# A change to a kernel

A Trainium2 kernel in raw Bass. Each change is traced through the code before it is run; then its result is given, and at the end why.

## The inputs

From the reference program:

~~~python
D_MODEL = 1024
BATCH = 1
SEQ = 256
DEPTH = 2
N_A_LAYERS = DEPTH // 2
N_B_LAYERS = DEPTH - N_A_LAYERS
RMS_EPS = 1e-6
GATED_NORM_EPS = 1e-5
SSM_EXPAND = 2
SSM_D_INNER = SSM_EXPAND * D_MODEL
SSM_HEAD_DIM = 64
SSM_N_HEADS = SSM_D_INNER // SSM_HEAD_DIM
SSM_N_GROUPS = 8
SSM_D_STATE = 128
SSM_CONV = 4
SSM_CHUNK = 128
SSM_CONV_DIM = SSM_D_INNER + 2 * SSM_N_GROUPS * SSM_D_STATE
SSM_IN_DIM = SSM_D_INNER + SSM_CONV_DIM + SSM_N_HEADS
ATT_PATTERNS = ((128, 1), (512, 4), (2048, 16))
ATT_N_GROUPS = len(ATT_PATTERNS)
ATT_HEAD_DIM = 128
ATT_HEADS_PER_GROUP = 8
ATT_KV_HEADS_PER_GROUP = 2
ATT_Q_DIM = ATT_N_GROUPS * ATT_HEADS_PER_GROUP * ATT_HEAD_DIM
ATT_KV_DIM = ATT_N_GROUPS * ATT_KV_HEADS_PER_GROUP * ATT_HEAD_DIM
ATT_OUT_DIM = ATT_HEADS_PER_GROUP * ATT_HEAD_DIM
ROPE_DIM = ATT_HEAD_DIM // 4
ROPE_THETA = 500000.0
FFN_DIM = 2816
FFN_CONV = 3
CHUNK = 64
RET_HEADS = 4
RET_QK_DIM = 256
RET_V_DIM = 512
RET_QK_W = RET_HEADS * RET_QK_DIM
def setup_inputs(seed=0):
    out = dict(first_inputs(seed))
    for name, value in second_inputs(seed + 1).items():
        if name != "x":
            out[name + "_2"] = value
    return out
def setup_inputs(seed=0):
    import zlib
    import numpy as np
    out = dict(_drawn_inputs(seed))
    spreads = {}
    factors = {'ssm_conv_b': 2.733,
     'ssm_d': 5.885,
     'ssm_norm': 3.941,
     'kv_norm': 8.0,
     'b_norm': 8.0,
     'ffn_norm': 3.376,
     'b_gate_2': 8.0,
     'ret_gn_g_2': 6.129,
     'conv_ln_g_2': 5.001,
     'conv_ln_b_2': 5.593,
     'b_conv_out_2': 3.33,
     'norm_xattn_g_2': 8.0,
     'norm_mem_g_2': 8.0,
     'norm_ffn_g_2': 2.776,
     'ffn_dw_b_2': 4.089,
     'norm_final_g_2': 2.842}
    for name, (base, spread) in spreads.items():
        noise = np.random.default_rng([zlib.crc32(name.encode()), seed]).standard_normal(out[name].shape)
        drawn = base * np.exp(spread * noise) if base else spread * noise
        out[name] = __import__('jax').numpy.asarray(drawn.astype(out[name].dtype))
    for name, factor in factors.items():
        out[name] = (out[name] * factor).astype(out[name].dtype)
    return out
~~~

## The kernel

This version passes the check below. Parts that the changes do not touch are left out, as marked.

~~~python
from contextlib import ExitStack, contextmanager
import numpy as np
import concourse.bass as bass
import concourse.mybir as mybir
F32 = mybir.dt.float32
F32R = mybir.dt.float32r
I32 = mybir.dt.int32
ACT = mybir.ActivationFunctionType
ALU = mybir.AluOpType
AX_X = mybir.AxisListType.X
P = 128
T = 256
TT = T // P
D = 1024
DC = D // P
# ... lines 16 to 18 left out
GROUPS_S = 8
SSM_TAPS = 4
FFN = 2816
FC = FFN // P
FFN_TAPS = 3
# ... lines 24 to 37 left out
HALF_TURN = float(np.nextafter(np.float32(np.pi), np.float32(0)))
WIDE = 2048
NARROW = (FC // 2) * P
RAW = 5
HI = 3
# ... lines 43 to 48 stand in the diff
    s += [("up_a", "feat", DC, FC, 0), ("down", "pair", FC // 2, 16, DC)]
    s += [("att_k", "feat", DC, 3, 0), ("att_v", "tok", DC, 3, DC), ("att_q", "feat", DC, 12, 2 * DC)]
    s += [("att_o", "feat", DC, 4, 0)]
    s += [("up_a", "feat", DC, FC, 0), ("down", "pair", FC // 2, 16, DC)]
    for _ in range(LAYERS2):
# ... lines 54 to 58 left out
        s += [("up_b", "feat", DC, FC, 0), ("down", "pair", FC // 2, 16, DC)]
    return s
class Seg:
    def __init__(self, name, kind, nk, units, chunk0, base, at):
        self.name, self.kind, self.nk, self.units, self.chunk0 = name, kind, nk, units, chunk0
        self.base, self.at = base, at
        self.size = NARROW if kind == "pair" else WIDE
def plan():
    segs, base, rows = [], 0, {WIDE: 0, NARROW: 0}
    for name, kind, nk, units, chunk0 in segments():
        s = Seg(name, kind, nk, units, chunk0, base, 0)
        s.at = rows[s.size]
# ... lines 71 to 75 left out
    for s in segs:
        s.peel = s.units
        n, first = 0, s.base + s.peel
# ... lines 79 to 94 left out
    at, where = 0, {}
# ... lines 96 to 99 left out
class Engine:
    def __init__(self, eng, order=None):
        self.eng, self.order = eng, order
        self.seen, self.turn, self.steps = {}, None, {}
    def value(self, sem, more=0):
        n = self.seen.get(sem, 0) + more
        return n if self.turn is None else self.turn * self.steps.get(sem, 0) + n
    def wait(self, sem, n=1):
        self.seen[sem] = self.seen.get(sem, 0) + n
        self.eng.wait_ge(sem, self.value(sem))
    def passed(self, sem, n):
        self.seen[sem] = self.seen.get(sem, 0) + n
    def mark(self, ins):
        self.seen[self.order] = self.seen.get(self.order, 0) + 1
        ins.then_inc(self.order, 1)
# ... lines 115 to 117 left out
    def loop(self, turns, steps):
        before = dict(self.seen)
# ... lines 120 to 122 left out
        self.turn, self.steps = None, {}
        for sem, n in self.seen.items():
            grown = n - before.get(sem, 0)
            assert grown == steps.get(sem, 0), (sem, grown, steps.get(sem))
            self.seen[sem] = before.get(sem, 0) + turns * grown
    def sweep(self, seg, body, steps=None):
        for u in range(seg.peel):
            body(u, u)
        first = seg.peel
# ... lines 132 to 138 left out
def build(nc, dram):
# ... lines 140 to 144 left out
    with ExitStack() as ctx:
# ... lines 146 to 149 left out
        def sem(name):
            return ctx.enter_context(nc.semaphore(name))
# ... lines 152 to 156 left out
        in_both = sb("in_both", [P, IN_CHUNKS, 2, T], F32R)
        in_hi, in_lo = in_both[:, :, 0], in_both[:, :, 1]
# ... lines 159 to 171 left out
        def view(at, *shape):
            n = int(np.prod(shape))
            assert at + n <= ARENA, (at, n, ARENA)
            v = arena[:, at:at + n]
            names = "abcd"[:len(shape)]
            if len(shape) > 1:
                v = v.rearrange(f"p ({' '.join(names)}) -> p {' '.join(names)}",
                                **{k: s for k, s in zip(names[1:], shape[1:])})
            return v
# ... lines 181 to 194 left out
        xw = view(10688, 4, HEAD_S)
        b_tok = view(10944, P)
        seg_m = [view(at, TT, 4, P) for at in (11072, 12096)]
        prev = view(13120, T)
        e_off = [view(at, T) for at in (13376, 13632, 9568)]
# ... lines 200 to 205 stand in the diff
        a_p = [view(9216, ATT_G * P), view(9600, ATT_G * T)]
        a_pt = view(10368, 2, 3 * ATT_G, P)
        rope_t = [view(at, 2, T)[0:2 * ROPE] for at in (9216, 9728, 10240, 12672)]
        a_s = [view(13184, ATT_G * P), view(13568, ATT_G * T)]
        qk = view(0, RH, 4, T)
        ret_y = view(0, 16, T)
        rv_tok = view(4096, TT, RH * RV)
        gate = view(4096, 16, T)
# ... lines 214 to 239 left out
        acc = [bank(f"acc{i}") for i in range(4)]
# ... lines 241 to 244 left out
        unit_done = sem("unit_done")
        acc_free = sem("acc_free")
# ... lines 247 to 249 left out
        v_order, a_order, p_order = sem("v_order"), sem("a_order"), sem("p_order")
# ... lines 251 to 257 left out
        early_v = sem("early_v")
# ... lines 259 to 261 left out
        inh_ready = sem("inh_ready")
        in_ready = sem("in_ready")
        hid_ready = sem("hid_ready")
        gin_ready = sem("gin_ready")
        conv_ready = sem("conv_ready")
        silu_ready = sem("silu_ready")
# ... lines 268 to 311 left out
        rs_v = sem("rs_v")
        ro_mm = sem("ro_mm")
        ro_a = sem("ro_a")
        v_mid = sem("v_mid")
        rstd_a = sem("rstd_a")
# ... lines 317 to 322 stand in the diff
        ln_v = sem("ln_v")
        ln_a = sem("ln_a")
        lnv_mm = sem("lnv_mm")
        lns_a = sem("lns_a")
        lnn_v = sem("lnn_v")
# ... lines 328 to 338 left out
        def walk():
            left = list(segs)
            def take(name):
                s = left.pop(0)
                assert s.name == name, (s.name, name)
                return s
            take.base = lambda: left[0].base
            take.next = lambda: left[0]
            return take
        n = NORM_PIECES
        pieces = [("norm", n), ("groups", GROUPS_S), ("norm", n), ("hid", FC)]
        pieces += [("norms", 2 * n), ("heads", ATT_H), ("norm", n), ("hid", FC)]
        pieces += LAYERS2 * [("norm", n), ("ret", 8), ("memory", n), ("conv", 2), ("mix", 4), ("xheads", XH),
                             ("norm", n), ("hid", FC)]
        piece, made, count = {}, {}, {"all": 0, "vector": 0, "pool": 0}
        for name, n in pieces:
            maker = "pool" if name in ("groups", "hid", "ret", "mix") else "vector"
            piece.setdefault(name, []).append(count["all"])
            made.setdefault(name, []).append(count[maker])
            count["all"] += n
# ... lines 359 to 364 stand in the diff
            return [acc[g % 4][:, m * T:(m + 1) * T] for m in range(2)]
        def scaled_units(nth):
            return EARLY * (nth + 1 - (nth > 4) - (nth > 7))
        def unit_bank(seg, j):
            return acc[(seg.base + j) % (2 if seg.name == "att_q" else 4)]
        def slots(first, n):
            at = first % IN_CHUNKS
            return slice(at, at + n)
        def wide_banks(g):
            first = g - g % 2
            return [acc[(first + m) % 4][:] for m in range(2)]
        def wcol(name, off=0):
            return cols[:, bass.ds(off + col[name], 1)]
# ... lines 378 to 381 left out
        def stages(*first_stack, second):
            for stage in first_stack:
                stage()
            for l in range(LAYERS2):
                for stage in second(l):
# ... lines 387 to 394 left out
        def _(sp):
# ... lines 396 to 426 left out
            def load(seg):
                src = dram["wide"] if seg.size == WIDE else dram["narrow"]
                def body(u, j):
# ... lines 430 to 434 left out
                    sp.wait_ge(unit_done, u + (seg.base - RAW + 1))
# ... lines 436 to 447 left out
            for s in segs:
# ... lines 449 to 454 left out
                if s.name == "gates":
                    sp.wait_ge(gin_ready, made["ret"][layer] + 8)
# ... lines 457 to 463 left out
        def _(pe):
            E = Engine(pe)
            take = walk()
            mm, transpose = nc.tensor.matmul, nc.tensor.transpose
            def parts(name, nth, n, each, low, per=1, first=0):
                high, made_low = piece[name][nth] + first, made[name][nth] + first
                return [(range(each * p, each * (p + 1)), high + per * (p + 1), low, made_low + per * (p + 1)) for p in range(n)]
            def units(name, second_half=None, after=None, needs=None, bank=None, within=None, early=None, early_at=0, stats=None, wide_tail=False):
                seg = take(name)
                wide = seg.kind == "tok_pair"
                nk, tiles = seg.nk, (2 if seg.kind in ("feat", "tok") or wide else 1)
                pair = seg.kind == "pair"
                halves = pair or wide
                def body(u, j):
# ... lines 478 to 481 left out
                    if pair and j % 2:
                        pe.wait_ge(gin_ready, second_half - 3)
                    if pair and j % 2 == 0:
                        pe.wait_ge(acc_free, u + (seg.base - 3))
                    if bank is not None:
                        pe.wait_ge(acc_free, u + seg.base)
# ... lines 488 to 493 stand in the diff
                    if seg.name == "att_q" and j >= 2:
                        pe.wait_ge(acc_free, g - 1)
                    own = acc[(seg.base + j // 2 % 2) % 4] if pair else unit_bank(seg, j) if bank is None else bank
                    outs = wide_banks(g) if wide else [own[:, m * T:(m + 1) * T] for m in range(tiles)]
                    def product(m, k, w, moving, start=False, stop=False):
                        first = early_at if early is not None and j < EARLY else seg.chunk0
                        if seg.name == "ssm_out" and k >= 14:
                            first -= 22
                        c = (first + k + (nk * (j % 2) if halves else 0)) % IN_CHUNKS
                        at = slice(m * P, (m + 1) * P)
# ... lines 504 to 510 stand in the diff
                                first = seg.chunk0 - (22 if seg.name == "ssm_out" and k >= 14 else 0)
                                c = first + k + (nk * (j % 2) if pair else 0)
                                ins = mm(own[:], hi[:, k, :], in_both[:, c].rearrange("p a l -> p (a l)"),
                                         start=k == 0 and begins, stop=k == nk - 1 and ends)
                            return ins
                        if begins and not ends:
                            both_parts(range(nk))
                        elif begins:
                            both_parts(range(1))
                        for k in range(nk):
                            if pair and j % 2 and k == nk - 3:
                                pe.wait_ge(gin_ready, second_half)
                            last = product(0, k, lo, in_hi)
                        if ends:
                            last = both_parts(range(1 if begins else 0, nk))
                    elif early == -1 and j == 0:
                        for m in range(tiles):
                            for k in range(nk):
                                if m == 0:
                                    if k == 0:
                                        pe.wait_ge(half_hi, 1)
                                    if k == nk // 2:
# ... lines 533 to 548 left out
                    elif early is not None and j < EARLY:
                        for m in range(tiles):
# ... lines 551 to 561 left out
                            if j == 1 and m == 0 and early == -1:
                                pe.wait_ge(sq_sum, 1)
                                mm(pA[:, 0:T], ones[:], sq[:, 0, :], start=True, stop=True).then_inc(ssum_ready, 1)
# ... lines 565 to 568 left out
                    elif needs and j == (0 if early is None else EARLY):
                        for m in range(tiles):
                            for chunks, high, _, _ in needs:
                                if m == 0:
                                    pe.wait_ge(inh_ready, high)
# ... lines 574 to 581 left out
                    else:
                        for m in range(tiles):
                            for k in range(nk):
                                if pair and j % 2 and k == nk - 3:
                                    pe.wait_ge(gin_ready, second_half)
# ... lines 587 to 591 left out
                    last.then_inc(unit_done, 1)
                    if after:
                        after(u, j)
                def groups(u, pieces):
# ... lines 596 to 600 left out
                    hi, lo = (w[:].rearrange("p (k n) -> p k n", k=nk) for w in weights(g))
                    for ready, signal in ((0, 1), (2, 3)):
                        for piece_of in pieces:
                            pe.wait_ge(inh_ready if ready == 0 else piece_of[2], piece_of[signal])
# ... lines 605 to 612 left out
                    if pieces[-1][0][-1] == nk - 1:
                        last.then_inc(unit_done, 1)
                return seg, body, groups
            def some_chunks(seg, u, ks, back, high, low, low_sem=in_ready):
# ... lines 617 to 621 left out
                hi, lo = (w[:].rearrange("p (k n) -> p k n", k=DC) for w in weights(g))
                pe.wait_ge(inh_ready, high)
# ... lines 624 to 631 left out
                if ks[-1] == DC - 1:
                    last.then_inc(unit_done, 1)
            def project(name, second_half=None, after=None, needs=None, **early):
                seg, body, _ = units(name, second_half, after, needs, **early)
                if seg.kind == "pair":
                    pe.wait_ge(acc_free, seg.base - 2)
                E.sweep(seg, body)
                return seg
            def norm_stats():
                E.wait(sum_ready, 1 + DC)
                mm(pA[:, 0:T], ones[:], ssum, start=True, stop=True).then_inc(ssum_ready, 1)
            def two_norm_stats():
                E.wait(sum_ready, 1 + DC)
                pe.wait_ge(twice_ready, 1)
                mm(pA[:, T:2 * T], ones[:], ssum2, start=True, stop=True)
                mm(pA[:, 0:T], ones[:], ssum, start=True, stop=True).then_inc(ssum_ready, 1)
            def ssd_first(g):
                pe.wait_ge(silu_ready, 2 * g + 2)
# ... lines 650 to 660 left out
            def ssd_second(g):
# ... lines 662 to 665 left out
                mm(pD[:, 0:T], b_tok, xw, start=True, stop=True).then_inc(st_mm, 1)
# ... lines 667 to 993 left out
        def _(dve):
            E = Engine(dve, v_order)
            take = walk()
            tt, ts, stt = nc.vector.tensor_tensor, nc.vector.tensor_scalar, nc.vector.scalar_tensor_tensor
            recip = nc.vector.reciprocal
            def split(u, seg, j):
                g = seg.base + j
                if isinstance(u, int) and g >= total:
                    return
                n = sizes[g]
                dve.wait_ge(hi_ready, u + (seg.base + 1))
                tt(w_lo[g % RAW][:, 0:n], raw[g % RAW][:, 0:n], w_hi[g % HI][:, 0:n], ALU.subtract).then_inc(lo_ready, 1)
            def scale_unit(seg, nth, u):
                dve.wait_ge(unit_done, seg.base + u + 1)
                bank = acc[(seg.base + u) % 4][:].rearrange("p (m l) -> p m l", m=2)
                tt(bank, bank, rstd[:].unsqueeze(1).broadcast_to([P, 2, T]), ALU.mult).then_inc(early_v, 1)
            def project(name, first=None, second=None, steps=None, last_first=False, between=False, nth=None, behind=0, at=6):
                seg = take(name)
                def body(u, j):
                    banks = banks_of(seg.base + j)
                    fixed = isinstance(u, int)
                    late = nth is not None and fixed and u < max(2, behind)
                    ahead = between or last_first and fixed and u == seg.units - 1
                    mine = not late and seg.base + j + 2 not in elsewhere
                    if mine and not ahead:
                        split(u + 2, seg, j + 2)
                    if nth is not None and fixed and u < EARLY:
                        if u >= 2 and not behind:
                            scale_unit(seg, nth, u)
                        dve.wait_ge(early_v, scaled_units(nth) + u + 1)
                    if first:
                        dve.wait_ge(unit_done, u + (seg.base + 1))
                        first(u, j, banks)
                    if late and behind:
                        if u == 1:
                            scale_unit(seg, nth, 2)
                        if u < 3:
                            split(u + 4, seg, j + 4)
                        elif u in (4, 5):
                            split(u + 3, seg, j + 3)
                        elif u == at:
                            split(9, seg, 9)
                    if mine and ahead:
                        split(u + 2, seg, j + 2)
                    if second:
                        second(u, j, banks)
                E.sweep(seg, body, steps)
                return seg
# ... lines 1042 to 1064 left out
            def residual(name, nth=None, gain=None, at=0, twice=False, beside=None, final=False):
# ... lines 1066 to 1107 left out
                def first(u, j, banks):
                    if kind == "pair":
                        if j % 2:
                            m = u // 2 if isinstance(u, int) else E.turn * 2 + j // 2
                            c = x[:, bass.ds(m, 1), :]
                            out = acc[(seg_base + j // 2 % 2) % 4]
                            added(c, out, side_by_side(name, j, last + 1)).then_inc(acc_free, 2)
                    elif kind == "deep":
                        c = x[:, bass.ds(u, 1), :]
                        added(c, acc[(seg_base + u) % 4], side_by_side(name, j, last + 1)).then_inc(acc_free, 1)
# ... lines 1118 to 1122 left out
                def second(u, j, banks):
                    if beside:
                        beside(u, j, banks)
                    if not (isinstance(u, int) and u == last):
                        sums_of(u, j)
# ... lines 1128 to 1142 left out
            def residual_pairs(name, nth, gain, at):
# ... lines 1144 to 1146 left out
                def add(u):
                    dve.wait_ge(unit_done, seg.base + u + 1)
                    bank = acc[(seg.base + u) % 4]
                    for m in range(2):
                        c = x[:, 2 * u + m, :]
                        ins = tt(c, bank[:, m * T:(m + 1) * T], c, ALU.add)
# ... lines 1153 to 1192 left out
            def scaled(name, src, r, out, signal, chunks=range(DC)):
                for c in chunks:
                    column = two_gain[:, c:c + 1] if name is None else wcol(name, c)
                    ins = stt(out=out[:, c, :], in0=src[:, c, :], scalar=column, in1=r[:], op0=ALU.mult, op1=ALU.mult)
# ... lines 1197 to 1216 left out
            def conv4(u):
# ... lines 1218 to 1220 left out
                for late in range(1, SSM_TAPS):
                    for m in range(2):
# ... lines 1223 to 1226 left out
                        ins = stt(out=o, in0=banks[m][:, 0:T - late], scalar=w, in1=o, op0=ALU.mult, op1=ALU.add)
# ... lines 1228 to 1283 left out
            def ssd_gate(g):
                dve.wait_ge(silu_ready, 17 + g)
                dve.wait_ge(y_ready, g + 1)
                y = xbc[:, 2 * g:2 * g + 2, :]
                tt(y, y, acc[g % 4][:].rearrange("p (c l) -> p c l", c=2), ALU.mult).then_inc(acc_free, 1)
# ... lines 1289 to 1295 left out
            def group_scaled(batch):
                y = xbc[:, 0:16]
                for i in range(4):
                    g = 4 * batch + i
                    dve.wait_ge(back_mm, g - g % 2 + 2)
                    for c in range(2):
                        ins = stt(out=y[:, 2 * g + c, :], in0=y[:, 2 * g + c, :], scalar=wcol("ssm_norm", 2 * g + c),
                                  in1=(pA, pB)[i // 2][:, i % 2 * T:(i % 2 + 1) * T], op0=ALU.mult, op1=ALU.mult)
                        E.mark(ins) if c == 0 else ins.then_inc(scaled_v, 1)
            def mamba():
# ... lines 1306 to 1314 left out
                for i in range(DC // 2):
                    dve.wait_ge(x_in[i], 16)
                    for c in (2 * i, 2 * i + 1):
                        ts(in_hi[:, DC + c, :], x[:, c, :], wcol("a_norm", c), None, ALU.mult).then_inc(early_hi, 1)
# ... lines 1319 to 1405 left out
                dve.wait_ge(inh_ready, piece["groups"][0] + GROUPS_S)
                tt(in_lo[:, 0:2, :], xbc[:, 14:16, :], in_hi[:, 0:2, :], ALU.subtract).then_inc(group_low, 1)
# ... lines 1408 to 1410 left out
            def taps3(out, bank, w, bias, last_to):
                def step(n):
                    if n == 0:
                        E.mark(ts(out, bank, w(2), None, ALU.mult) if bias is None else ts(out, bank, w(2), bias, ALU.mult, ALU.add))
                        return
                    o = out[:, n:T]
                    ins = stt(out=o, in0=bank[:, 0:T - n], scalar=w(2 - n), in1=o, op0=ALU.mult, op1=ALU.add)
                    E.mark(ins) if n == 1 else ins.then_inc(last_to, 1)
                return step
            def ffn_a(layer):
                def run():
                    nth = 2 * layer
# ... lines 1423 to 1425 left out
                    def first(u, j, banks):
                        r = j % 2
                        dve.wait_ge(gin_ready, u + (hid0 - 1))
                        a = taps3(f_g[:, r, :], banks[0], lambda t: wcol(conv, u * FFN_TAPS + t), None, conv_ready)
                        b = taps3(f_v[:, r, :], banks[1], lambda t: wcol(conv, u * FFN_TAPS + (FC * FFN_TAPS + t)), None, acc_free)
                        for n in range(FFN_TAPS):
                            if n:
                                E.settle(1)
                            a(n)
                            if n:
                                E.settle(2 - n)
                            b(n)
                    project(name, first, steps={v_order: 4}, nth=nth, behind=8)
                    E.passed(silu_ready, FC)
                    E.passed(inh_ready, FC)
# ... lines 1441 to 1443 left out
                    residual("down", nth + 1, "kv_norm", 0, twice=layer == 1, beside=angles if layer else memory_norm)
                    if layer:
                        stt(out=ssum2, in0=ssum, scalar=wcol("eps_rms"), in1=ssum2, op0=ALU.mult, op1=ALU.add
                            ).then_inc(twice_ready, 1)
                return run
            def ffn_b(l):
# ... lines 1450 to 1467 stand in the diff
                    else:
                        residual("down", final=True)
                return run
            def att_max(h, t):
                n = 2 * h + t
# ... lines 1473 to 1476 left out
                for i, b in enumerate(banks):
                    w = b.shape[-1]
                    ins = tt(a_s[t][:, at:at + w], b, att_masks[t][:, at:at + w], ALU.add)
                    at += w
                    E.mark(ins) if i < len(banks) - 1 else ins.then_inc(sc_read, 1)
# ... lines 1482 to 1487 left out
            def att_low(h):
                dve.wait_ge(inh_ready, piece["heads"][0] + h + 1)
                tt(in_lo[:, h, :], turn_z[:, 0:T], in_hi[:, h, :], ALU.subtract).then_inc(in_ready, 1)
# ... lines 1491 to 1498 left out
            def attention():
# ... lines 1500 to 1502 left out
                def queries(u, j, banks):
                    if j == 0:
                        dve.wait_ge(in_ready, made["norms"][0] + NORM_PIECES)
# ... lines 1506 to 1582 left out
            def glu(u, j, banks):
                E.wait(silu_ready)
                tt(c_pad[:, bass.ds(u, 1), CTAPS - 1:], banks[0].unsqueeze(1), glu_s[:, j % 2].unsqueeze(1), ALU.mult
                   ).then_inc(acc_free, 1)
            def conv_tap(l, tap, between=None):
                for c in range(DC):
# ... lines 1589 to 1595 left out
                    if isinstance(tap, int) and tap == 0:
                        ins = ts(cvo[:, c, :], src, w, wcol(f"dw_b{l}", c), ALU.mult, ALU.add)
                    else:
                        ins = stt(out=cvo[:, c, :], in0=src, scalar=w, in1=cvo[:, c, :], op0=ALU.mult, op1=ALU.add)
                    E.mark(ins) if c < DC - 1 else ins.then_inc(dw_v, 1)
# ... lines 1601 to 1610 left out
            def ret_gate(l, u):
# ... lines 1612 to 1614 left out
                for c in range(2):
                    ins = stt(out=ret_y[:, 2 * u + c, :], in0=pB[:, c * T:(c + 1) * T], scalar=wcol(f"ret_gain{l}", 2 * u + c),
                              in1=ret_s[:, u % 2, c, :], op0=ALU.mult, op1=ALU.mult)
                    E.mark(ins) if c == 0 else ins.then_inc(gated_v, 1)
            def ret_gated(l, u, banks):
                y, side = gate[:, u:u + 1, :], side_s[:, u % 2:u % 2 + 1, :]
# ... lines 1621 to 1623 left out
                tt(y, side, y, ALU.mult).then_inc(acc_free, 1)
            def mixer(l):
                def run():
# ... lines 1627 to 1632 left out
                    def between(u, j, banks):
                        glu(u, j, banks)
                        if l == 0 and j == 4:
                            E.wait(std_ready)
# ... lines 1637 to 1698 left out
                    def mixed(u, j, banks):
                        for m in range(2):
                            y = gate[:, bass.ds(u * 2 + (DC + m), 1), :]
                            ins = stt(out=y, in0=banks[m].unsqueeze(1), scalar=wcol(f"b_conv{l}", u * 2 + m), in1=y,
# ... lines 1703 to 1773 left out
        def _(act):
            E = Engine(act, a_order)
            take = walk()
            copy, fn = nc.scalar.copy, nc.scalar.activation
            def split(u, seg, j):
                g = seg.base + j
                if isinstance(u, int) and g >= total:
                    return
                n = sizes[g]
                turn = u // 4 if isinstance(u, int) else None
                act.wait_ge(raw_in[g % RAW], 16 * ((g // RAW) + 1) if turn is not None else E.turn * 16 + 16 * (g // RAW + 1))
                if g >= HI:
                    act.wait_ge(unit_done, u + (seg.base - HI + 1))
                copy(w_hi[g % HI][:, 0:n], raw[g % RAW][:, 0:n]).then_inc(hi_ready, 1)
            def project(name, use=None, steps=None, lag=0, nth=None, behind=0):
                seg = take(name)
                def used(u, j):
                    act.wait_ge(unit_done, u + (seg.base + 1))
                    if nth is not None and isinstance(u, int) and u < EARLY:
                        act.wait_ge(early_v, scaled_units(nth) + u + 1)
                    use(u, j, banks_of(seg.base + j))
                def body(u, j):
                    if nth is not None and isinstance(u, int) and u < max(2, behind):
                        if u >= 2:
                            split(u + 2, seg, j + 2)
                        if not behind:
                            used(u, j)
                            return
                        first = ((0, 0, 0, 1, 2, 4, 5, 7, 8), (0, 0, 0, 1, 2, 3, 4, 5, 7))[lag]
                        for late in range(first[u], first[u + 1]):
                            used(late, late)
                        return
                    if seg.base + j + 2 not in elsewhere:
                        split(u + 2, seg, j + 2)
                    if use and not (isinstance(u, int) and u < lag):
                        used(u - lag, j - lag)
                assert not lag or seg.peel
                E.sweep(seg, body, steps)
                for u in range(seg.units - lag, seg.units):
                    used(u, u)
                return seg
# ... lines 1815 to 1840 left out
            def residual(name, nth, gain, at):
                seg = take(name)
                def high(u):
                    act.wait_ge(acc_free, seg.base + u + 1)
                    for c in (2 * u, 2 * u + 1):
                        fn(in_hi[:, at + c, :], x[:, c, :], ACT.Copy, scale=wcol(gain, c)).then_inc(early_hi, 1)
# ... lines 1847 to 1884 left out
            def ssd_exp(g):
# ... lines 1886 to 1888 left out
                for t in range(TT):
                    for h in range(4):
                        row = seg_m[g % 2][:, t, h, :]
                        ins = fn(row, row, ACT.Exp, bias=cs[:, t, 4 * g + h:4 * g + h + 1])
                        E.mark(ins) if 4 * t + h < 7 else ins.then_inc(dec_a, 1)
            def ssd_state(g):
# ... lines 1895 to 1897 left out
                copy(prev, pD[:, 0:T]).then_inc(prev_a, 1)
# ... lines 1899 to 1901 left out
            def group_std(batch):
# ... lines 1903 to 1905 left out
                fn(small[:, 8 * batch:8 * batch + 8], pB[:, 8 * batch:8 * batch + 8], ACT.Sqrt, bias=wcol("eps_ln"),
                   scale=1.0 / (SSM_IN // GROUPS_S)).then_inc(group_a, 1)
            def group_high(g):
                act.wait_ge(scaled_v, g + 1)
                at = DC + 2 * g if g < 7 else 0
                copy(in_hi[:, at:at + 2, :], xbc[:, 2 * g:2 * g + 2, :]).then_inc(inh_ready, 1)
            def mamba():
                for i in range(DC // 2):
                    act.wait_ge(x_in[i], 16)
                    fn(sq[:, 2 * i:2 * i + 2, :], x[:, 2 * i:2 * i + 2, :], ACT.Square).then_inc(sq_ready, 1)
                    if i == 0:
                        act.wait_ge(first_in, 16)
                        copy(w_hi[0][:, 0:WIDE // 2], raw[0][:, 0:WIDE // 2]).then_inc(half_hi, 1)
                    if i == 1:
                        act.wait_ge(raw_in[0], 16)
                        copy(w_hi[0][:, WIDE // 2:], raw[0][:, WIDE // 2:]).then_inc(hi_ready, 1)
# ... lines 1922 to 1940 left out
                def dt_rows():
                    act.wait_ge(cs_mm, 1)
                    copy(cs_t, pD[0:64, 0:P]).then_inc(cst_a, 1)
                    act.wait_ge(dt_v, 4)
                    fn(dec_st, dec_st, ACT.Exp).then_inc(dt_a, 1)
                def tap(u):
                    act.wait_ge(unit_done, u + 1)
                    if u < EARLY:
                        act.wait_ge(early_v, u + 1)
# ... lines 1950 to 1952 left out
                    if u >= 3:
                        act.wait_ge(silu_ready, u - 2)
                    for m, chunk in enumerate(conv_chunks(u)):
                        ins = fn(cv[u % 3][:, m, :], acc[u % 4][:, m * T:(m + 1) * T], ACT.Identity, bias=wcol("ssm_conv_b", chunk),
                                 scale=wcol("ssm_conv_w", chunk * SSM_TAPS + SSM_TAPS - 1))
                        E.mark(ins) if m == 0 else ins.then_inc(tap_a, 1)
                def silu(u):
                    act.wait_ge(acc_free, u + 1)
                    c = conv_chunks(u)
                    out = xbc[:, c[0]:c[1] + 1, :] if u % 2 == 0 else xbc[:, c[0]:32:8, :]
                    fn(out, cv[u % 3], ACT.Silu).then_inc(silu_ready, 1)
# ... lines 1964 to 1996 left out
                def gate_silu(g):
                    act.wait_ge(unit_done, 17 + g)
                    fn(acc[g % 4][:], acc[g % 4][:], ACT.Silu).then_inc(silu_ready, 1)
# ... lines 2000 to 2036 left out
            def hidden(ready):
                def use(u, j, banks):
                    r = j % 2
                    E.wait(conv_ready)
                    fn(f_s[:, r, :], f_g[:, r, :], ACT.Silu).then_inc(silu_ready, 1)
                    ready(u)
                    copy(in_hi[:, bass.ds(u + DC, 1), :], f_h[:, r, :].unsqueeze(1)).then_inc(inh_ready, 1)
                return use
            def ffn_a(layer):
                def run():
                    norm()
                    project("up_a", hidden(lambda u: E.wait(hid_ready)), steps={conv_ready: 1, hid_ready: 1}, lag=1,
                            nth=2 * layer, behind=8)
# ... lines 2050 to 2052 left out
                        if layer == 1 and j == 5:
                            act.wait_ge(ang_v, 1)
                            E.mark(fn(sin2, ang[:, 2, :], ACT.Sin))
                            fn(cos2, ang[:, 3, :], ACT.Sin).then_inc(trig_a, 1)
                    project("down", beside)
                return run
# ... lines 2059 to 2067 stand in the diff
                act.wait_ge(mx_v, 2 * h + t + 1)
                if h:
                    act.wait_ge(pt_mm, 3 * h)
                fn(a_p[t], a_s[t], ACT.Exp, bias=small[:, t:t + 1], accum_out=small[:, 2 + t:3 + t]).then_inc(exp_a, 1)
            def att_norm(h, t):
                act.wait_ge(den_v, 2 * h + t + 1)
                fn(a_p[t], a_p[t], ACT.Copy, scale=small[:, 4 + t:5 + t]).then_inc(pn_v, 1)
            def att_turned(h, part):
# ... lines 2076 to 2078 left out
                src, first, n = ((turn_z[:, T:2 * T], 4, 2), (turn_x[:], 0, 4), (turn_y[:, 0:3 * P], 6, 3))[part]
                copy(a_pt[:, h % 2, first:first + n, :], src).then_inc(pt_a, 1)
            def att_high(h):
                act.wait_ge(o_mm, h + 1)
                copy(in_hi[:, h, :], turn_z[:, 0:T]).then_inc(inh_ready, 1)
            def rope_out(n, bank, scale):
                act.wait_ge(unit_done, rope_units[n] + 1)
                if n < 3:
                    act.wait_ge(early_v, EARLY * 2 + n + 1)
# ... lines 2088 to 2142 left out
            def glu_gate(base, u, j, banks):
                act.wait_ge(acc_free, u + (base - 1))
                fn(glu_s[:, j % 2, :], banks[1], ACT.Sigmoid).then_inc(silu_ready, 1)
# ... lines 2146 to 2167 left out
            def ret_std(l, h):
# ... lines 2169 to 2176 left out
                fn(small[:, 12:14], small[:, 10:12], ACT.Sqrt, bias=wcol("eps_ln"), scale=1.0 / RV).then_inc(rstd_a, 1)
            def ret_scaled(l, h):
                n = RH * l + h
                act.wait_ge(rrec_v, n + 1)
                for t, bk in enumerate((pC, pD)):
                    ins = fn(o_tok[h][:, :, t, :], bk[:].rearrange("p (a n) -> p a n", a=2), ACT.Copy, scale=small[:, 14 + t:15 + t])
                    E.mark(ins) if t == 0 else ins.then_inc(ro_a, 1)
            def ret_silu(l, seg, u):
                n = 8 * l + u
                act.wait_ge(unit_done, seg.base + u + 1)
                if n >= 2:
                    act.wait_ge(gated_v, n - 1)
                fn(ret_s[:, u % 2], acc[(seg.base + u) % 4][:].rearrange("p (m l) -> p m l", m=2), ACT.Silu).then_inc(acc_free, 1)
            def ret_high(l, u):
                act.wait_ge(gated_v, 8 * l + u + 1)
                copy(in_hi[:, 2 * u + RET_AT:2 * u + RET_AT + 2, :], ret_y[:, 2 * u:2 * u + 2, :]).then_inc(inh_ready, 1)
            def mixer(l):
                def run():
# ... lines 2195 to 2199 left out
                    E.wait(y_ready, 8)
# ... lines 2201 to 2221 left out
                    def conv_stats(u, j, banks):
                        if u >= 2:
                            act.wait_ge(acc_free, out_base + u - 1)
                        copy(side_s[:, u % 2, :], banks[1]).then_inc(side_a, 1)
# ... lines 2226 to 2235 left out
                    def conv_branch(u, j, banks):
# ... lines 2237 to 2240 left out
                        E.wait(lnn_v, NORM_PIECES // 2)
# ... lines 2242 to 2246 left out
                    def mixed(u, j, banks):
                        E.wait(val_ready)
                        copy(in_hi[:, bass.ds(u * 2 + MIX_AT, 2), :], gate[:, bass.ds(u * 2 + DC, 2), :]).then_inc(inh_ready, 1)
# ... lines 2250 to 2252 left out
            def x_exp(l, h):
# ... lines 2254 to 2257 left out
                for t in range(TT):
                    ins = fn(x_p[:, b, t, :], (pA, pB)[b][:, t * T:(t + 1) * T], ACT.Exp, bias=small[:, 2 * b + t:2 * b + t + 1],
                             accum_out=small[:, 4 + 2 * b + t:5 + 2 * b + t])
                    E.mark(ins) if t == 0 else ins.then_inc(xexp_a, 1)
            def x_turned(l, h):
                act.wait_ge(xpt_mm, XH * l + h + 1)
                copy(x_pt[:, h], pC[:].rearrange("p (s l) -> p s l", s=TT)).then_inc(xpt_a, 1)
            def x_high(l, h):
                act.wait_ge(xo_mm, XH * l + h + 1)
                at = HEADS_AT + 2 * h
                copy(in_hi[:, at:at + 2, :], (pD, pB)[h % 2][:].rearrange("p (c l) -> p c l", c=2)).then_inc(inh_ready, 1)
            def cross(l):
                def run():
# ... lines 2271 to 2283 left out
                    for u in range(4):
                        if u == 3:
                            act.wait_ge(unit_done, v.base + u + 1)
                            v_out(u, u, None)
                        split(u + 2, v, u + 2)
                        if u == 1:
                            act.wait_ge(unit_done, v.base + u + 1)
# ... lines 2291 to 2304 left out
            E.wait(ssum_ready)
            root(pB[:, 0:2], 1.0 / D, "eps_rms", std_ready, small[:, 0:2])
        @block.gpsimd
        def _(pool):
            E = Engine(pool, p_order)
            take = walk()
            tt, ts, stt = nc.gpsimd.tensor_tensor, nc.gpsimd.tensor_scalar, nc.gpsimd.scalar_tensor_tensor
            def skip(*names):
                for n in names:
                    take(n)
            def low_parts(name, first_piece, dst, src, before=None):
                seg = take(name)
                def body(u, j):
                    if before:
                        before(u, j)
                    pool.wait_ge(inh_ready, u + (first_piece + 1))
                    d = dst(u)
                    tt(in_lo[:, d, :], src(u, j), in_hi[:, d, :], ALU.subtract).then_inc(gin_ready, 1)
                E.sweep(seg, body)
            def ffn(name, n):
                def multiply(u, j):
                    seg_base, gates = seg.base, 16 + GROUPS_S + n * FC
                    pool.wait_ge(silu_ready, u + (gates + 1))
# ... lines 2328 to 2338 stand in the diff
            def mixer(l):
                def run():
                    skip("glu", "ret_q", "ret_k", "ret_v")
                    low_parts("ret_g", piece["ret"][l], lambda u: bass.ds(u * 2 + RET_AT, 2), lambda u, j: ret_y[:, bass.ds(u * 2, 2), :])
                    skip("gates", "ret_out", "mem_k")
                    low_parts("conv_out", piece["mix"][l], lambda u: bass.ds(u * 2 + MIX_AT, 2),
                              lambda u, j: gate[:, bass.ds(u * 2 + DC, 2), :])
# ... lines 2346 to 2351 left out
            def mamba():
                for g in range(GROUPS_S):
                    ssd_mask(g)
                for g in range(GROUPS_S - 1):
                    pool.wait_ge(inh_ready, piece["groups"][0] + g + 1)
                    d = slice(DC + 2 * g, DC + 2 * g + 2)
                    tt(in_lo[:, d, :], xbc[:, 2 * g:2 * g + 2, :], in_hi[:, d, :], ALU.subtract).then_inc(gin_ready, 1)
# ... lines 2359 to 2362 left out
def tiles(w, order=None):
# ... lines 2364 to 2367 left out
    nk, per = (8, 2) if k == D else ((16, 1) if k == 16 * P else (FC // 2, 1))
# ... lines 2369 to 2392 left out
    for first, sign in ((0, f(-1)), (ROPE, f(1))):
        t1[first:first + half, 0:T] = np.cos(ang)
        t1[first:first + half, T:2 * T] = sign * np.sin(ang)
    for t, at in ((0, 640), (1, 1024)):
# ... lines 2397 to 2412 left out
def arrays(v):
# ... lines 2414 to 2440 left out
    taps = lambda w: np.asarray(w).reshape(w.shape[0], -1, P).transpose(2, 1, 0).reshape(P, -1)
# ... lines 2442 to 2477 left out
~~~

## The check

Each version is built for the chip and then run in the instruction-level simulator with its race detector on. The run must end, and the outputs must be finite and agree with the reference within bounds. A version can fail by a data race, a semaphore race, a deadlock, NaN or inf, wrong values, a read of memory that it has not written, or a refusal by the build. The simulator fills memory that was never written with NaN and refuses most reads of bytes that still belong to an earlier tile.

## Change 1, to the kernel above

~~~diff
--- before.py
+++ after.py
@@ -43,6 +43,7 @@
 IN_CHUNKS = DC + FC
 CONV_AT, MIX_AT, MEM_AT, XN_AT, HEADS_AT, RET_AT, MIXER_AT, LATE_AT = 0, DC, 22, 0, DC, 6, 22, 22
 EARLY = 3
+TWO_FROM, TWO_TO = 8, 19
 WARM = 20, 8, 2, 5
 def segments():
     s = [("xbc", "feat", DC, 16, 0), ("z", "feat", DC, 8, 0), ("ssm_out", "deep", SSM_C, 8, DC)]
@@ -200,6 +201,7 @@
         cs_t = view(9824, P)[0:TT * HEADS_S]
         mem0 = view(4096, DC, T)
         f_g, f_v, f_s, f_h = (view(512 * n, 2, T) for n in range(4))
+        f_b = view(4096, 2, 2, T)
         kq_t = view(0, ATT_G * (ATT_KV + ATT_H), T)
         k_t, q_t = kq_t[:, 0:ATT_G * ATT_KV], kq_t[:, ATT_G * ATT_KV:]
         v_tok = view(7680, TT, ATT_G * ATT_KV * HD)
@@ -317,6 +319,7 @@
         rrec_v = sem("rrec_v")
         rt_mm = sem("rt_mm")
         side_a = sem("side_a")
+        side_b = sem("side_b")
         gated_v = sem("gated_v")
         ln_sum = sem("ln_sum")
         ln_mm = sem("ln_mm")
@@ -359,6 +362,10 @@
             count[maker] += n - (name == "groups")
         def side_by_side(name, j, units):
             return name == "down" and j < units - 2 or name == "ssm_out" and 2 <= j < units - 1 or name == "ret_out"
+        casts_ahead = {0: 4, 1: 5, 2: 6, 4: 7, 5: 8, 7: 9}
+        def two_banks(seg, u):
+            pair = (seg.base + TWO_FROM - 1) % 4 // 2 ^ 1 ^ (u - TWO_FROM) % 2
+            return acc[2 * pair], acc[2 * pair + 1]
         def weights(g):
             return w_hi[g % HI], w_lo[g % RAW]
         def banks_of(g):
@@ -488,6 +495,8 @@
                     elif wide:
                         if j % 2 == 0:
                             pe.wait_ge(acc_free, u + (seg.base - 2))
+                    elif seg.name == "up_b" and j >= TWO_FROM:
+                        pe.wait_ge(acc_free, g - 1)
                     elif not pair and g >= 4:
                         pe.wait_ge(acc_free, u + (seg.base - 3))
                     hi, lo = (w[:, 0:nk * (4 if wide else tiles) * P].rearrange("p (k n) -> p k n", k=nk) for w in weights(g))
@@ -504,7 +513,21 @@
                         if seg.kind in ("tok", "tok_pair"):
                             return mm(outs[m], moving[:, c, at], w[:, k, :], start=start, stop=stop)
                         return mm(outs[m], w[:, k, at], moving[:, c, :], start=start, stop=stop)
-                    if side_by_side(seg.name, j, seg.units):
+                    if seg.name == "up_b" and TWO_FROM <= j < TWO_TO:
+                        banks = two_banks(seg, j)
+                        def both_inputs(m, ks):
+                            for k in ks:
+                                ins = mm(banks[m][:], hi[:, k, m * P:(m + 1) * P], in_both[:, seg.chunk0 + k].rearrange("p a l -> p (a l)"),
+                                         start=k == 0, stop=k == nk - 1)
+                            return ins
+                        for m in range(2):
+                            both_inputs(m, range(1))
+                        for m in range(2):
+                            for k in range(nk):
+                                mm(banks[m][:, 0:T], lo[:, k, m * P:(m + 1) * P], in_hi[:, seg.chunk0 + k, :], start=False, stop=False)
+                        for m in range(2):
+                            last = both_inputs(m, range(1, nk))
+                    elif side_by_side(seg.name, j, seg.units):
                         begins, ends = not (pair and j % 2), not pair or j % 2 == 1
                         def both_parts(ks):
                             for k in ks:
@@ -1450,18 +1473,49 @@
                 def run():
                     norm(f"f_norm{l}", 5 + 3 * l)
                     hid0 = made["hid"][2 + l]
-                    def first(u, j, banks):
-                        g = taps3(f_g[:, j % 2, :], banks[1], lambda t: wcol(f"f_conv{l}", u * FFN_TAPS + t),
+                    nth = 5 + 3 * l
+                    seg = take("up_b")
+                    def taps(u, gate):
+                        g = taps3(f_g[:, u % 2, :], gate, lambda t: wcol(f"f_conv{l}", u * FFN_TAPS + t),
                                   wcol(f"f_bias{l}", u), conv_ready)
                         for n in range(FFN_TAPS):
                             g(n)
                             if n < FFN_TAPS - 1:
                                 E.settle()
-                    def second(u, j, banks):
+                    def first(u):
+                        if u < EARLY:
+                            dve.wait_ge(early_v, scaled_units(nth) + u + 1)
+                        dve.wait_ge(unit_done, seg.base + u + 1)
+                        taps(u, banks_of(seg.base + u)[1])
+                    def second(u):
                         E.wait(silu_ready)
                         dve.wait_ge(gin_ready, u + (hid0 - 1))
-                        tt(f_h[:, j % 2, :], f_s[:, j % 2, :], banks[0], ALU.mult).then_inc(acc_free, 1)
-                    project("up_b", first, second, steps={v_order: 2, silu_ready: 1}, between=True, nth=5 + 3 * l, behind=8, at=7)
+                        tt(f_h[:, u % 2, :], f_s[:, u % 2, :], banks_of(seg.base + u)[0], ALU.mult).then_inc(acc_free, 1)
+                    def halves_added(u):
+                        banks, f = two_banks(seg, u), f_b[:, u % 2]
+                        for m in range(2):
+                            dve.wait_ge(side_b, 2 * ((TWO_TO - TWO_FROM) * l + u - TWO_FROM) + m + 1)
+                            ins = tt(f[:, m, :], f[:, m, :], banks[m][:, 0:T], ALU.add)
+                            E.mark(ins) if m == 0 else ins.then_inc(acc_free, 1)
+                    for u in range(TWO_FROM):
+                        first(u)
+                        if u == 1:
+                            scale_unit(seg, nth, 2)
+                        if u in casts_ahead:
+                            split(casts_ahead[u], seg, casts_ahead[u])
+                        second(u)
+                    split(TWO_FROM + 2, seg, TWO_FROM + 2)
+                    for u in range(TWO_FROM, TWO_TO):
+                        halves_added(u)
+                        dve.wait_ge(acc_free, seg.base + u + 1)
+                        taps(u, f_b[:, u % 2, 1])
+                        E.passed(silu_ready, 1)
+                        split(u + 3, seg, u + 3)
+                    for u in range(TWO_TO, seg.units):
+                        first(u)
+                        if u < seg.units - 1:
+                            split(u + 3, seg, u + 3)
+                        second(u)
                     E.passed(inh_ready, FC)
                     if l + 1 < LAYERS2:
                         residual("down", 6 + 3 * l, f"mix_norm{l + 1}", 0)
@@ -2059,9 +2113,42 @@
             def ffn_b(l):
                 def run():
                     norm()
-                    base = take.base()
-                    project("up_b", hidden(lambda u: act.wait_ge(acc_free, u + (base + 1))), steps={conv_ready: 1},
-                            nth=5 + 3 * l, behind=8)
+                    seg = take("up_b")
+                    def silu(u):
+                        E.wait(conv_ready)
+                        fn(f_s[:, u % 2, :], f_g[:, u % 2, :], ACT.Silu).then_inc(silu_ready, 1)
+                    def high(u):
+                        copy(in_hi[:, u + DC, :], f_h[:, u % 2, :]).then_inc(inh_ready, 1)
+                    def used(u):
+                        silu(u)
+                        act.wait_ge(acc_free, seg.base + u + 1)
+                        high(u)
+                    def side(u):
+                        act.wait_ge(unit_done, seg.base + u + 1)
+                        for m in range(2):
+                            copy(f_b[:, u % 2, m, :], two_banks(seg, u)[m][:, T:2 * T]).then_inc(side_b, 1)
+                    done = (0, 1, 2, 4, 5, 7)
+                    for n in range(6):
+                        split(n + 4, seg, n + 4)
+                        for u in range(done[n], done[n + 1] if n < 5 else done[n]):
+                            used(u)
+                    silu(TWO_FROM - 1)
+                    split(TWO_FROM + 2, seg, TWO_FROM + 2)
+                    for u in range(TWO_FROM, TWO_TO):
+                        side(u)
+                        split(u + 3, seg, u + 3)
+                        if u > TWO_FROM:
+                            E.wait(hid_ready)
+                        else:
+                            act.wait_ge(acc_free, seg.base + u)
+                            high(u - 1)
+                        silu(u)
+                    E.wait(hid_ready)
+                    high(TWO_TO - 1)
+                    for u in range(TWO_TO, seg.units):
+                        if u < seg.units - 1:
+                            split(u + 3, seg, u + 3)
+                        used(u)
                     project("down")
                 return run
             def att_exp(h, t):
@@ -2328,11 +2415,18 @@
                     pool.wait_ge(acc_free, u + (seg_base + 1))
                     pool.wait_ge(gin_ready, u + (made["hid"][n] - 1))
                     tt(f_h[:, j % 2, :], f_s[:, j % 2, :], f_v[:, j % 2, :], ALU.mult).then_inc(hid_ready, 1)
+                def multiply_sum(u, j):
+                    if not TWO_FROM <= u < TWO_TO:
+                        return
+                    pool.wait_ge(silu_ready, 16 + GROUPS_S + n * FC + 8 * (n - 1) + u + 1)
+                    pool.wait_ge(acc_free, u + (seg.base + 1))
+                    pool.wait_ge(gin_ready, u + (made["hid"][n] - 1))
+                    tt(f_h[:, j % 2, :], f_s[:, j % 2, :], f_b[:, j % 2, 0, :], ALU.mult).then_inc(hid_ready, 1)
                 def run():
                     nonlocal seg
                     seg = take.next()
                     low_parts(name, piece["hid"][n], lambda u: bass.ds(u + DC, 1), lambda u, j: f_h[:, j % 2].unsqueeze(1),
-                              multiply if name == "up_a" else None)
+                              multiply if name == "up_a" else multiply_sum)
                     skip("down")
                 seg = None
                 return run
~~~

### Trace

1. Hunks in order.
 - Constants `TWO_FROM, TWO_TO = 8, 19`.
 - `f_b = view(4096, 2, 2, T)`: arena elements 4096 to 5119.
 - New semaphore `side_b`.
 - `casts_ahead`, and `two_banks`, which names pairs of `acc` banks.
 - PE: `up_b` units from 8 on wait `acc_free` at `g - 1`. Units 8 to 18 write two whole banks with 512-column products.
 - DVE `ffn_b`: `project` is replaced by explicit loops. Units 8 to 18 add the bank halves into `f_b`, then run the taps.
 - ACT `ffn_b`: `project` is replaced by `split`, `silu`, `high`, `used` and `side` loops, touching `f_s`, `f_b`, `in_hi`, `silu_ready`, `side_b`, `inh_ready` and `hid_ready`.
 - Pool: `multiply_sum` makes `f_h` for units 8 to 18 and increments `hid_ready`.

2. Do the banks collide? Let p be the pair holding unit 7, in bank (base+7)%4. `two_banks` gives unit 8 the pair p^1, unit 9 pair p, unit 10 p^1, and so on to unit 17 on p and unit 18 on p^1. Unit 8 waits `acc_free >= base+7`, so units 0 to 6 are freed, and only unit 7, on p, may be live. Unit 9 waits base+8, so unit 7 is freed. Unit 10 waits base+9, so unit 8 is freed. Unit 19 sits in (base+19)%4, which is unit 7's bank, in p. It waits base+18, which covers unit 17. Unit 20 waits base+19, which covers unit 18; unit 21 waits base+20. The pairs stay apart.

3. Is the accumulation right? Each bank gets one 512-wide `start=True` product at k=0, then `lo` times `in_hi` into columns 0:T with `start=False`, then the 512-wide k=1..7. m=0 and m=1 are in different banks, so one start does not clear the other's bits; the Trainium skill's PSUM page limits the clearing to the bank that holds the output. 512 fp32 fill one bank exactly. The left half holds hi·hi plus lo·hi, the right half hi·lo, and their sum is the three-product result.

4. DVE, early units. The old `project` with `behind=8, at=7` split 4, 5, 6 at u=0, 1, 2, then 7, 8 at u=4, 5, and 9 at u=7, with `scale_unit` of unit 2 at u=1. `casts_ahead = {0: 4, 1: 5, 2: 6, 4: 7, 5: 8, 7: 9}` gives the same. Then come split 10, and `split(u + 3)` for 11 up to 21 inside the two-bank loop. Unit 19 splits 22 and unit 20 splits 23, the first two of `down`. The old loop reached the same last index, 21+2=23.

5. DVE, units 8 to 18. `halves_added(8)` waits `side_b` for 1, then 2 (l=0), and adds a bank half from PSUM to an SBUF half: one PSUM input, which is legal. The second add increments `acc_free`, and `dve.wait_ge(acc_free, seg.base + u + 1)` precedes the taps, so the same-engine read-after-write is guarded by a semaphore. Could `taps(u)` overwrite `f_g[u%2]` before `silu(u-2)` read it, now that `E.passed(silu_ready, 1)` only counts? ACT issues `side(u)` after `silu(u-1)`, ACT is strict FIFO, and the DVE waits for `side(u)`. That suspicion closes.

6. ACT, early units. `done = (0, 1, 2, 4, 5, 7)`: n=0 splits 4 and uses 0; n=1 splits 5, uses 1; n=2 splits 6, uses 2 and 3; n=3 splits 7, uses 4; n=4 splits 8, uses 5 and 6; n=5 splits 9, uses none. Then `silu(7)` and split 10. Each `used(u)` calls `high(u)`, so units 0 to 6 have given seven `inh_ready` increments by now.

7. ACT, units 8 to 18, by hand. The lines are:
 `if u > TWO_FROM:` / `E.wait(hid_ready)` / `else:` / `act.wait_ge(acc_free, seg.base + u)` / `high(u - 1)` / then `silu(u)` one level out.
 Is `high(u - 1)` run on every trip? Its indentation equals that of the `act.wait_ge` line, so it belongs to the `else`.
 - u=8: `side(8)`, split 11, wait `acc_free` base+8, `high(7)`, `silu(8)`. `inh_ready` of this piece is now 8.
 - u=9: `side(9)`, split 12, wait for one `hid_ready`, no `high(8)`, `silu(9)`.
 - u=10: `side(10)`, split 13, wait for a second `hid_ready`, no `high(9)`.
 - After the loop only `high(TWO_TO - 1)`, that is `high(18)`, appears.
 So `high(8)` to `high(17)`, ten copies, are never issued.

8. Pool against that. `low_parts` runs `before(u, j)`, then `pool.wait_ge(inh_ready, u + (first_piece + 1))`. At u=8 `multiply_sum(8)` waits `silu_ready`, `acc_free` and `gin_ready`. `silu(8)` is issued and the adds of unit 8 increment `acc_free`; the last is `gin_ready` at `made["hid"][n] + 7`, which the low parts of units 0 to 6 meet. It multiplies and increments `hid_ready` once. Pool then waits for `inh_ready` at first_piece+9. Eight increments of this piece exist. The ninth can only be `high(18)`, after the ACT loop.

9. Does ACT reach `high(18)`? At u=9 its `hid_ready` wait is met by `multiply_sum(8)`. At u=10 it needs the increment of `multiply_sum(9)`, which Pool issues only after passing the `inh_ready` wait of u=8. ACT waits for Pool and Pool for ACT. Could another engine raise `inh_ready` meanwhile? The printed increments are all on the ACT stream, and the DVE only does `E.passed(inh_ready, FC)`. Nothing breaks the cycle, on any schedule.

10. Does something fail sooner? The region of `f_b` is first written by `side(8)`, after `unit_done` of up_b unit 8, far behind the mixer's use of `gate`. For reuse, `side(10)` follows the `hid_ready` of unit 8 and `silu(8)`, which waited for the taps' `conv_ready`, so both readers of `f_b[0]` are done. `multiply_sum` reads only SBUF, legal for Pool. Its count `16 + GROUPS_S + n * FC + 8 * (n - 1) + u + 1` adds eight `silu_ready` per mixer. `glu_gate` increments it once per unit, but the printed lines do not show the unit count of `glu`. No refusal by the build shows in the printed lines.

11. Weighing. Banks, accumulation, weight splits and buffer reuse hold. The certain fault is `high(u - 1)` under the `else`: in the first `ffn_b`, Pool stops at unit 8's `inh_ready` wait and ACT at u=10's `hid_ready` wait; the others then starve behind them. The forecast is a deadlock in the simulated run.

Verdict before the run: it deadlocks (chance of passing: 4 in 100).

### Result

The version deadlocked.

~~~text
DeadlockException: Deadlock detected!
simulate(): machine quiescent with 53 timeline(s) still parked — deadlock:
  core 0 I-11442: parked on SemWait { wait: SyncWait { sync_type: semaphore, id: 108, ant_name: Some("acc_free"), wait_mode: sem_ge_imm, wait_value: Some(214), wait_reg: None }, receive_overhead_ns: 29 }
  core 0 I-114
~~~

## Trying a fix

Steps 7 to 9 found this fault. The printed `acc_free` wait for 214 is likely PE at `up_b` unit 13 (`g - 1`), starved behind that cycle; `up_b`'s base is left out, and the message is cut at `I-114`. `high(u - 1)` must run on both branches.

~~~diff
--- before.py
+++ after.py
@@ -2142,5 +2142,5 @@
                         else:
                             act.wait_ge(acc_free, seg.base + u)
-                            high(u - 1)
+                        high(u - 1)
                         silu(u)
                     E.wait(hid_ready)
~~~

Each trip now issues `high(u - 1)` after the wait that covers its `f_h`: `acc_free` for unit 7, `hid_ready` for units 8 to 17. With `high(18)` the piece reaches 22 `inh_ready` increments, and Pool can pass unit 8. Eleven `hid_ready` waits match eleven multiplies. The remaining risk is a fault hidden so far: the left-out uses of arena elements 4096 to 5119, or the `silu_ready` count, which rests on eight `glu` units. Chance of passing: 88 in 100.

The patched version passed the check.

The run confirms that the indentation was the deciding fault: with `high(u - 1)` on every trip, the version ends with correct values in the simulator; the patched version was not run on a chip. The patch cures the fault and gives up no part of the change, since the two-bank products and `side` copies stay. The passing run also speaks for the `f_b` region and the `silu_ready` count, which the forecast left open. That the 214 is PE's wait stays a guess, since it rests on the left-out base of `up_b`.

## Why change 1 failed

The deciding rule comes from the code: a wait needs an increment that is not itself behind that wait. Before the change, `hidden` protected these lines: its `use` made the `in_hi` copy with its `inh_ready` increment for each unit, right after `ready(u)`, with no branch between them. A chip would hang too, since its engines also meet only through these semaphores (not run).

The trace in hindsight. Steps 7 to 9 decided it, and their order of events holds.

Step 7, "After the loop only `high(TWO_TO - 1)`, that is `high(18)`, appears": `used(19)` to `used(21)` call `high` as well. They come later, so the count of ten missing copies and the cycle stand.

The patched version shows that the banks, split schedule and buffer reuse of steps 2 to 5 and 10 pass the simulator, as does the `8 * (n - 1)` count that step 10 left open on the unprinted units of `glu`; this settles nothing about the chip. Step 9's search for other `inh_ready` increments and step 10's earlier use of the `f_b` region rested partly on left-out lines.

To carry over. When a loop puts a wait under an if/else, check for each trip that the copy which raises the consumer's semaphore still runs once for every unit that the consumer counts, whichever branch is taken, and count increments against the other engine's next wait.
